# Host-side rearrangement of expert_v into contiguous half-width chunks, and the load of those chunks in the expert loop

A Trainium2 kernel in raw Bass, reviewed for correctness before it was run.

## The reference

~~~python
import jax, jax.numpy as jnp
from jax import lax
import numpy as np
D_MODEL = 1024
BATCH = 1
SEQ = 1024
DEPTH = 1
ATT_HEADS = 8
ATT_HEAD_DIM = 64
ATT_WIDTH = ATT_HEADS * ATT_HEAD_DIM
Q_BLOCK = 128
FORGET_BIAS_CENTER = 2.0
GM_GROUPS = 4
GM_GROUP_DIM = 128
GM_WIDTH = GM_GROUPS * GM_GROUP_DIM
GM_CHUNK = 128
PEER_HEADS = 8
PEER_KEY_DIM = 256
PEER_HALF = PEER_KEY_DIM // 2
N_KEYS = 128
N_EXPERTS = N_KEYS * N_KEYS
PEER_TOPK = 16
PEER_TOK_BLOCK = 128
IN_COLS = 3 * ATT_WIDTH + ATT_HEADS + 2 * GM_WIDTH + 2 * D_MODEL
SPLIT_POINTS = (ATT_WIDTH, 2 * ATT_WIDTH, 3 * ATT_WIDTH, 3 * ATT_WIDTH + ATT_HEADS,
                3 * ATT_WIDTH + ATT_HEADS + 2 * GM_WIDTH,
                3 * ATT_WIDTH + ATT_HEADS + 2 * GM_WIDTH + D_MODEL)
EPS = 1e-6
kernel_name = "fox_gmlp_peer_adaln_hybrid"
def rmsnorm(x, g):
    xf = x.astype(jnp.float32)
    y = xf * lax.rsqrt(jnp.mean(xf * xf, axis=-1, keepdims=True) + EPS)
    return (y * g.astype(jnp.float32)).astype(x.dtype)
def layernorm(x, g):
    xf = x.astype(jnp.float32)
    mu = jnp.mean(xf, axis=-1, keepdims=True)
    var = jnp.mean(jnp.square(xf - mu), axis=-1, keepdims=True)
    return ((xf - mu) * lax.rsqrt(var + EPS) * g.astype(jnp.float32)).astype(x.dtype)
def modulate(h, shift, scale):
    return h * (1.0 + scale[:, None, :]) + shift[:, None, :]
def fox_attention(q, k, v, log_f):
    B, S, H, Dh = q.shape
    nb = S // Q_BLOCK
    cum = jnp.cumsum(log_f.astype(jnp.float32), axis=1)
    cum_k = jnp.transpose(cum, (0, 2, 1))
    k_pos = jnp.arange(S)
    q_blocks = q.reshape(B, nb, Q_BLOCK, H, Dh).transpose(1, 0, 2, 3, 4)
    cq_blocks = cum_k.reshape(B, H, nb, Q_BLOCK).transpose(2, 0, 1, 3)
    starts = jnp.arange(nb) * Q_BLOCK
    scale = ATT_HEAD_DIM ** -0.5
    def one_block(args):
        q_blk, cq_blk, start = args
        s = jnp.einsum('bqhd,bkhd->bhqk', q_blk, k).astype(jnp.float32) * scale
        s = s + cq_blk[..., :, None] - cum_k[..., None, :]
        q_pos = start + jnp.arange(Q_BLOCK)
        causal = q_pos[:, None] >= k_pos[None, :]
        s = jnp.where(causal[None, None], s, -jnp.inf)
        p = jax.nn.softmax(s, axis=-1).astype(v.dtype)
        return jnp.einsum('bhqk,bkhd->bqhd', p, v)
    out = lax.map(one_block, (q_blocks, cq_blocks, starts))
    return out.transpose(1, 0, 2, 3, 4).reshape(B, S, H * Dh)
def gmlp_spatial_gating(z, ln_g, w_s, b_s):
    B, S, _ = z.shape
    u, v = jnp.split(z, 2, axis=-1)
    v = layernorm(v, ln_g)
    nc = S // GM_CHUNK
    v = v.reshape(B, nc, GM_CHUNK, GM_GROUPS, GM_GROUP_DIM)
    tril = jnp.tril(jnp.ones((GM_CHUNK, GM_CHUNK), dtype=bool))
    w = jnp.where(tril[None], w_s, jnp.zeros_like(w_s))
    mixed = jnp.einsum('gts,bcsgd->bctgd', w, v) + b_s.T[None, None, :, :, None]
    return u * mixed.reshape(B, S, GM_WIDTH)
def peer(h, w_query, sub_keys, expert_u, expert_v):
    B, S, D = h.shape
    n = B * S
    hf = h.reshape(n, D)
    q = (hf @ w_query).reshape(n, PEER_HEADS, 2, PEER_HALF)
    scores = jnp.einsum('nhpd,hpkd->nhpk', q, sub_keys).astype(jnp.float32)
    s_top, i_top = lax.top_k(scores, PEER_TOPK)
    cand_s = (s_top[:, :, 0, :, None] + s_top[:, :, 1, None, :]).reshape(n, PEER_HEADS, PEER_TOPK * PEER_TOPK)
    cand_i = (i_top[:, :, 0, :, None] * N_KEYS + i_top[:, :, 1, None, :]).reshape(n, PEER_HEADS, PEER_TOPK * PEER_TOPK)
    best_s, best_pos = lax.top_k(cand_s, PEER_TOPK)
    idx = jnp.take_along_axis(cand_i, best_pos, axis=-1)
    gates = jax.nn.softmax(best_s, axis=-1).astype(h.dtype)
    nblk = n // PEER_TOK_BLOCK
    def one_block(args):
        h_blk, idx_blk, g_blk = args
        u = jnp.take(expert_u, idx_blk, axis=0)
        act = jax.nn.gelu(jnp.einsum('thkd,td->thk', u, h_blk))
        vv = jnp.take(expert_v, idx_blk, axis=0)
        return jnp.einsum('thk,thkd->td', g_blk * act, vv)
    out = lax.map(one_block, (hf.reshape(nblk, PEER_TOK_BLOCK, D),
                              idx.reshape(nblk, PEER_TOK_BLOCK, PEER_HEADS, PEER_TOPK),
                              gates.reshape(nblk, PEER_TOK_BLOCK, PEER_HEADS, PEER_TOPK)))
    return out.reshape(B, S, D)
def setup_inputs(seed: int = 0) -> dict:
    key = jax.random.key(seed)
    ks = jax.random.split(key, 20)
    nrm = jax.random.normal
    L, D = DEPTH, D_MODEL
    return {
        "x": nrm(ks[0], (BATCH, SEQ, D), jnp.float32),
        "c": nrm(ks[1], (BATCH, D), jnp.float32),
        "w_mod": nrm(ks[2], (L, D, 6 * D), jnp.float32) * (0.5 * D ** -0.5),
        "b_mod": nrm(ks[3], (L, 6 * D), jnp.float32) * 0.02,
        "norm1_g": 1.0 + 0.05 * nrm(ks[4], (L, D), jnp.float32),
        "w_in": nrm(ks[5], (L, D, IN_COLS), jnp.float32) * D ** -0.5,
        "b_forget": FORGET_BIAS_CENTER + 0.5 * nrm(ks[6], (L, ATT_HEADS), jnp.float32),
        "ln_v_g": 1.0 + 0.05 * nrm(ks[7], (L, GM_WIDTH), jnp.float32),
        "w_spatial": nrm(ks[8], (L, GM_GROUPS, GM_CHUNK, GM_CHUNK), jnp.float32) * GM_CHUNK ** -0.5,
        "b_spatial": 1.0 + 0.1 * nrm(ks[9], (L, GM_GROUPS, GM_CHUNK), jnp.float32),
        "w_branch_a": nrm(ks[10], (L, ATT_WIDTH, D), jnp.float32) * ATT_WIDTH ** -0.5,
        "w_branch_b": nrm(ks[11], (L, GM_WIDTH, D), jnp.float32) * GM_WIDTH ** -0.5,
        "w_out": nrm(ks[12], (L, D, D), jnp.float32) * D ** -0.5,
        "norm2_g": 1.0 + 0.05 * nrm(ks[13], (L, D), jnp.float32),
        "w_query": nrm(ks[14], (L, D, PEER_HEADS * PEER_KEY_DIM), jnp.float32) * D ** -0.5,
        "sub_keys": nrm(ks[15], (L, PEER_HEADS, 2, N_KEYS, PEER_HALF), jnp.float32) * PEER_HALF ** -0.5,
        "expert_u": nrm(ks[16], (L, N_EXPERTS, D), jnp.float32) * D ** -0.5,
        "expert_v": nrm(ks[17], (L, N_EXPERTS, D), jnp.float32) * PEER_HEADS ** -0.5,
        "final_g": 1.0 + 0.05 * nrm(ks[18], (D,), jnp.float32),
    }
def reference(x, c, w_mod, b_mod, norm1_g, w_in, b_forget, ln_v_g, w_spatial, b_spatial,
              w_branch_a, w_branch_b, w_out, norm2_g, w_query, sub_keys, expert_u, expert_v,
              final_g):
    B, S, D = x.shape
    for l in range(DEPTH):
        mod = jax.nn.silu(c) @ w_mod[l] + b_mod[l]
        sh1, sc1, g1, sh2, sc2, g2 = jnp.split(mod, 6, axis=-1)
        h = modulate(rmsnorm(x, norm1_g[l]), sh1, sc1)
        proj = h @ w_in[l]
        q, k, v, f_logit, z, gate_a, gate_b = jnp.split(proj, SPLIT_POINTS, axis=-1)
        log_f = jax.nn.log_sigmoid(f_logit + b_forget[l])
        y_a = fox_attention(q.reshape(B, S, ATT_HEADS, ATT_HEAD_DIM),
                            k.reshape(B, S, ATT_HEADS, ATT_HEAD_DIM),
                            v.reshape(B, S, ATT_HEADS, ATT_HEAD_DIM), log_f)
        y_b = gmlp_spatial_gating(jax.nn.gelu(z), ln_v_g[l], w_spatial[l], b_spatial[l])
        merged = (jax.nn.sigmoid(gate_a) * (y_a @ w_branch_a[l])
                  + jax.nn.sigmoid(gate_b) * (y_b @ w_branch_b[l]))
        x = x + g1[:, None, :] * (merged @ w_out[l])
        h2 = modulate(rmsnorm(x, norm2_g[l]), sh2, sc2)
        x = x + g2[:, None, :] * peer(h2, w_query[l], sub_keys[l], expert_u[l], expert_v[l])
    return rmsnorm(x, final_g)
_drawn_inputs = setup_inputs
def setup_inputs(seed=0):
    import zlib
    import numpy as np
    out = dict(_drawn_inputs(seed))
    spreads = {}
    factors = {'b_mod': 3.358,
     'norm1_g': 4.522,
     'b_forget': 2.716,
     'ln_v_g': 8.0,
     'b_spatial': 4.318,
     'norm2_g': 14.066}
    for name, (base, spread) in spreads.items():
        noise = np.random.default_rng([zlib.crc32(name.encode()), seed]).standard_normal(out[name].shape)
        drawn = base * np.exp(spread * noise) if base else spread * noise
        out[name] = __import__('jax').numpy.asarray(drawn.astype(out[name].dtype))
    for name, factor in factors.items():
        out[name] = (out[name] * factor).astype(out[name].dtype)
    return out
~~~

## The kernel before

This version passed the check below.

Parts that the change does not touch are left out, as marked.

~~~python
from contextlib import ExitStack
import concourse.bass as bass
from concourse import mybir
F32 = mybir.dt.float32
F32R = mybir.dt.float32r
BF16 = mybir.dt.bfloat16
F16 = mybir.dt.float16
U32 = mybir.dt.uint32
ALU = mybir.AluOpType
ACT = mybir.ActivationFunctionType
AX = mybir.AxisListType
P = 128
D = 1024
SEQ = 1024
KD = D // P
TT = SEQ // P
HALF = 512
NH, DH = 8, 64
AW = NH * DH
GG, GD = 4, 128
GW = GG * GD
PH, TOPK, NKEYS = 8, 16, 128
PHALF = 128
NEXP = NKEYS * NKEYS
EPS = 1e-6
CW = 256
COL_K, COL_V, COL_F = AW, 2 * AW, 3 * AW
COL_U = 3 * AW + NH
COL_GV = COL_U + GW
COL_GATE = COL_U + 2 * GW
GATHERED = 3
DENSE = SEQ - GATHERED * P
HD = DENSE // 2
NEG = -1e30
LOWEST = -3.0e38
KB = 1024
BASE = 20992
RETRIEVE = "retrieve"
KEEP = 16512
class Core:
    def __init__(self, nc, ctx):
# ... lines 42 to 44 left out
        self.psum = ctx.enter_context(nc.psum_tensor("psum", [P, 8, HALF], F32))
        self.bank = [self.psum[:, n, :] for n in range(8)]
    def sem(self, name, lasting=False):
        stack, sems = {False: (self.early, self.early_sems), RETRIEVE: (self.second, self.second_sems)}.get(lasting, (None, None))
        s = (stack or self.ctx).enter_context(self.nc.semaphore(name))
# ... lines 50 to 76 left out
    def dram(self, name, shape, dt=F32):
        return self.nc.dram_tensor(name, shape, dt, kind="Internal").ap()
# ... lines 79 to 90 left out
class WeightRing:
# ... lines 92 to 107 left out
    def split_hi(self, nc, act, s, i, unit, parts=1):
        act.wait_ge(self.loaded[s], (i + 1) * 16 * parts)
        act.wait_ge(self.products, unit + 1)
        nc.scalar.activation(self.halves[s].hi[:], self.raw[s][:], ACT.Copy).then_inc(self.hi_done[s], 1)
    def split_lo(self, unit_of, eng, s, i, unit):
        eng.wait_ge(self.hi_done[s], i + 2)
# ... lines 114 to 133 left out
def split(nc, hi, lo, src):
    nc.vector.tensor_copy(hi, src)
    nc.vector.drain()
    return nc.vector.tensor_tensor(lo, src, hi.bitcast(F32), ALU.subtract)
def finish_mod(nc, dve, t, columns, a, b, g, first, end, scale, shift):
    cols = slice(first * KD, end * KD)
    nc.vector.tensor_tensor(t.mod[:, cols], columns, t.b_mod[:, cols], ALU.add)
# ... lines 141 to 171 left out
class Begin:
    def __init__(self, nc, core, t, ring, sk, w_query, sub_keys, h):
        self.nc, self.core, self.t, self.ring, self.sk, self.w_query, self.sub_keys, self.h = nc, core, t, ring, sk, w_query, sub_keys, h
        self.sk_t = core.at("rt_sk_t", 144, [P, 2 * PH, NKEYS])
# ... lines 176 to 206 left out
class Middle:
    U = 8
    NC = D // CW
    def __init__(self, nc, core, t, x, w_a, w_b, w_out, y, yb_hi, yb_lo, m, h2, x2_dram, begin):
        self.nc, self.core, self.t, self.begin = nc, core, t, begin
        self.x, self.w_a, self.w_b, self.w_out, self.x2_dram = x, w_a, w_b, w_out, x2_dram
# ... lines 213 to 250 left out
    def load_out(self, sp, c):
# ... lines 252 to 254 left out
        else:
            sp.wait_ge(self.out_hi, c - 1)
            self.out_lo_ready(sp, c - 2)
        sp.dma_start(self.raw[c % 2][:], self.w_out[0, :, c * CW:(c + 1) * CW].rearrange("(k p) n -> p k n", p=P)).then_inc(
            self.out_loaded[c % 2], 16)
    def load_x(self, sp, tile):
# ... lines 261 to 290 left out
    def split_hi(self, act, c):
        act.wait_ge(self.loaded[c % 2], (c // 2 + 1) * 32)
        if c >= 2:
            act.wait_ge(self.products, self.U * (c - 1))
        self.nc.scalar.activation(self.halves[c % 2].hi[:], self.raw[c % 2][:], ACT.Copy).then_inc(self.hi_done, 1)
    def split_lo(self, eng, unit_of, c):
        eng.wait_ge(self.hi_done, c + 1)
# ... lines 298 to 344 left out
    def vector(self, dve):
# ... lines 346 to 379 left out
        def halve(tile):
            cols = slice(tile * P, (tile + 1) * P)
            dve.wait_ge(self.affine, tile + 1)
            split(nc, self.h2.hi[:, :, cols], self.h2.lo[:, :, cols], self.tmp[tile % 2][:]).then_inc(self.halved, 1)
        dve.wait_ge(self.g_in, 16)
        for tile in range(TT + 1):
# ... lines 386 to 458 left out
def front(nc, core, t, x, c_in, b_mod, norm1_g, norm2_g, ln_v_g, b_forget, norm, ring, ring_g, w_in, w_mod, w_spatial, b_spatial,
# ... lines 460 to 475 left out
    NSMALL = 4 * KD + 6 * KD + GG - KD
    R_B, R_1, R_2, R_L = KD, 7 * KD, 8 * KD, 9 * KD
    assert NSMALL == R_L + GG
    PIECES = [(0, HALF), (HALF, D), (D, D + HALF), (D + HALF, 2 * D - CW), (2 * D - CW, 2 * D)]
    BY_ROW, BY_COLUMN = {0: 0, 2: HALF, 4: 2 * HALF}, {1: 0, 3: HALF}
# ... lines 481 to 498 left out
    GV, F, V, LAST = at_slot["gv"], at_slot["f"], at_slot["v"], len(slots) - 1
    TILES = 4 * D // CW
# ... lines 501 to 504 left out
    QK, QK_USES, GATE_SLOTS = V + 1, 8, 2 * D // P
# ... lines 506 to 516 left out
    UNITS, LAG_TURN, LAG_WEIGH = NH * TT, 2, 3
# ... lines 518 to 529 left out
    with nc.Block() as block:
        @block.sync
        def _(sp):
# ... lines 533 to 540 left out
            sp.dma_start(rows[R_1:R_2, :], one(norm1_g)).then_inc(rows_in, 16)
            sp.dma_start(rows[R_2:R_L, :], one(norm2_g)).then_inc(rows_in, 16)
            sp.dma_start(rows[R_L:NSMALL, :], one(ln_v_g)).then_inc(rows_in, 16)
            sp.dma_start(t.b_forget[0:NH, :], b_forget.rearrange("a h -> h a")).then_inc(bf_in, 16)
# ... lines 545 to 614 left out
        def _(dve):
# ... lines 616 to 737 left out
            dve.wait_ge(summed, TILES)
            finish_mod(nc, dve, t, core.bank[7][:, 0:4 * KD], t.a2, t.b2, t.norm2_g, 2, 6, 4, 3).then_inc(gates_ready, 1)
            for j in (2, 3):
                lower_qk(LAST, j)
# ... lines 742 to 1086 left out
class Ahead:
    FIRST, IN_HEADS, IN_TAIL = 2, 6, 3
    HEADS = IN_HEADS + IN_TAIL
    EVERY = NKEYS // 8
    EXTRA = 5
    BLOCKS = EVERY + EXTRA
    def __init__(self, nc, core, t, expert_u, h):
        self.nc, self.core, self.t, self.h = nc, core, t, h
        self.u_rows = expert_u[0].rearrange("(i j) d -> j i d", j=NKEYS)
# ... lines 1096 to 1115 left out
    def load(self, sp, n, m):
        sp.wait_ge(self.turned, n * 2 + 2)
        sp.dma_start(self.un[m][:], self.u_rows[:, bass.ds(self.block(n), 1), :].rearrange("j a d -> j (a d)")).then_inc(self.un_in[m], 16)
    def store(self, sp, n, half):
        sp.wait_ge(self.gelued, n * 2 + (half + 3))
        sp.dma_start(self.dram[bass.ds(n, 1), :, half, :].rearrange("a e t -> e (a t)"), self.g[half][:]).then_inc(self.stored[half], 16)
    def turn(self, pe, n, m, pair):
        pe.wait_ge(self.un_in[m], pair * 16 + 16)
# ... lines 1124 to 1168 left out
def retrieve(nc, core, t, ring, begin, w_query, h, pick_i, pick_j, gate, ahead, h_rows):
# ... lines 1170 to 1173 left out
    NSUM, ROUND = TOPK + 7 * 8 + 8, 1.5 * 2.0 ** 23
# ... lines 1175 to 1189 left out
    HB = P // 2
# ... lines 1191 to 1195 left out
    U = 4
    JOBS, FIRST_JOB = ahead.IN_HEADS, ahead.FIRST
    with nc.Block() as block:
# ... lines 1199 to 1315 left out
        def _(act):
# ... lines 1317 to 1372 left out
            for k in range(ahead.IN_TAIL):
# ... lines 1374 to 1376 left out
                for n in range(2 * k, 2 * k + 2):
                    act.wait_ge(h_turned, n + 1)
                    nc.scalar.activation(h_rows[:, n // 2, (n % 2) * HALF:(n % 2 + 1) * HALF], core.bank[4 + n % 2], ACT.Copy).then_inc(h_copied, 1)
                if k == 0:
                    one_hot(PH - 2)
# ... lines 1382 to 1386 left out
        def _(dve):
# ... lines 1388 to 1487 left out
            LAST = PH - 1
# ... lines 1489 to 1499 left out
class Scatter:
    G = 16
    def __init__(self, nc, core, t, ahead):
        self.nc, self.core, self.t, self.ahead = nc, core, t, ahead
        G, B = self.G, t.WB
# ... lines 1505 to 1508 left out
        self.gp = [core.at(f"sc_g{k}", 176 + 2 * k, [P, SEQ], F16) for k in range(2)]
        self.iota = core.at("sc_iota", 196, [P, NKEYS, 2], F16)
        places = [*range(140, 172, 4)]
        self.hot_j = [core.at(f"sc_hj{s}", places.pop(), [P, G // 2, NKEYS, 2], F16) for s in range(2)]
        self.hot_i, hot_g0, hot_g1 = ([core.at(f"sc_{n}{s}", places.pop(), [P, G // 2, NKEYS, 2], F16) for s in range(2)]
                                      for n in ("hi", "hg", "hl"))
        self.hot_g = [hot_g0, hot_g1]
        self.w = [core.at(f"sc_w{s}", 64 * s, [P, NKEYS, B]) for s in range(2)]
        self.copied, self.hot_dve, self.placed, self.evicted = (core.sem(f"sc_{n}") for n in ("copied", "hot_dve", "placed", "evicted"))
        self.stored = core.sems("sc_stored", 2)
    GATE_SCALE = 2.0 ** 15
    def prepare(self, pick_i, pick_j, gate, g_row, g_gate):
        nc, core, t = self.nc, self.core, self.t
        turned, iota_done, rounded = core.sem("sc_turned"), core.sem("sc_iota_done"), core.sem("sc_rounded")
        left = core.psum[:, 4:6, :].rearrange("p b n -> p (b n)")
        with nc.Block() as block:
            @block.gpsimd
            def _(pool):
                nc.gpsimd.iota(self.iota[:], pattern=[[1, NKEYS], [0, 2]], base=0, channel_multiplier=0,
                               allow_small_or_imprecise_dtypes=True).then_inc(iota_done, 1)
                pool.wait_ge(iota_done, 1)
# ... lines 1530 to 1545 left out
            def _(dve):
                for g in range(GATHERED):
                    tile = TT - GATHERED + g
                    nc.vector.scalar_tensor_tensor(out=g_row[:, :, g], in0=pick_i[:, tile, :], scalar=float(NKEYS),
                                                   in1=pick_j[:, tile, :], op0=ALU.mult, op1=ALU.add)
                    nc.vector.tensor_copy(g_gate[:, :, g], gate[:, tile, :])
                dve.wait_ge(rounded, 1)
                nc.vector.scalar_tensor_tensor(out=self.gp[1][:], in0=left, scalar=self.GATE_SCALE, in1=self.gp[0][:],
# ... lines 1554 to 1557 left out
    def pairs(self, v, g):
        return v[:, g * self.G:(g + 1) * self.G].rearrange("p (a b) -> p a b", b=2).unsqueeze(2).to_broadcast(
            [P, self.G // 2, NKEYS, 2])
    def vector(self, dve, then):
        nc = self.nc
        keys = self.iota[:].unsqueeze(1).to_broadcast([P, self.G // 2, NKEYS, 2])
        for g in range(self.GROUPS):
            s = g % 2
# ... lines 1566 to 1611 left out
                act.wait_ge(self.copied, 4 * g + q + 1)
                b0 = (g % self.NG) * self.G + q * 4
                self.nc.scalar.activation(self.w[s][:, :, b0:b0 + 4], self.core.bank[4 + q].rearrange("p (t j) -> p j t", t=4), ACT.Copy,
                                          scale=1.0 / self.GATE_SCALE).then_inc(self.evicted, 1)
            k = g // 3
            if k < self.JOBS and g % 3 < 2:
                ahead.gelu(act, self.job(k)[0], g % 3)
            if k + 1 < self.JOBS and g % 3 >= 1:
                (ahead.upper if g % 3 == 1 else ahead.lower)(act, *self.job(k + 1))
            if g == self.GROUPS - 1:
                act.wait_ge(self.evicted, 4 * self.GROUPS)
                self.store(act, self.TILES - 1)
            then(g)
    def store(self, eng, tile):
        eng.dma_start(self.t.w_dram[:, :, tile:tile + 1, :].rearrange("c j b n -> j c (b n)"),
                      self.w[tile % 2][:].rearrange("p (c e) t -> p c (e t)", e=2)).then_inc(self.stored[tile % 2], 16)
    def sync(self, sp, then):
        ahead = self.ahead
        for k in range(3):
            ahead.load(sp, *self.job(k))
        for g in range(self.GROUPS):
            tile, k = g // self.NG, g // 3
            if k < self.JOBS and g % 3 < 2:
                ahead.store(sp, self.job(k)[0], g % 3)
            if k + 3 < self.JOBS and g % 3 == 1:
                ahead.load(sp, *self.job(k + 3))
            if g % self.NG == self.NG - 1 and tile < self.TILES - 1:
                sp.wait_ge(self.evicted, 4 * (g + 1))
                self.store(sp, tile)
            then(g)
    def stored_all(self, eng):
        for s in range(2):
            eng.wait_ge(self.stored[s], self.TILES // 2 * 16)
def experts(nc, core, t, expert_u, expert_v, h, h_rows, acc, g_row, g_gate, ahead, scatter, end):
    PRIME = 24
    NSTEP = NKEYS // 2
    NB = DENSE // t.WB
    NKEPT = 4
    KEPT = NKEPT // 2
    NU = DENSE // P - KEPT
    PERIOD = 4
    PER = 4 * PERIOD - 2
    ROWS = 2 * GATHERED
    SLOTS = 2 * ROWS
    un = core.at("ex_un", 188, [P, 2, D])
    vn = core.at("ex_vn", 164, [P, 4, HALF])
    vh = Halves(core, "ex_v", 172, 180, [P, 4, HALF])
    w = [core.at(f"ex_w{s}", 84 + 5 * s, [P, NB, 2 * t.WB]) for s in range(2)]
    act_out = [core.at(f"ex_g{s}", 196 + 1.25 * s, [P, HD]) for s in range(2)]
    c_hi_at, c_lo_at = ([[core.at(f"ex_c_{n}{s}{e}", kb, [P, DENSE], F32R) for e, kb in enumerate(kbs)] for s, kbs in enumerate(sets)]
                        for n, sets in (("hi", ((64, 66.5), (74, 76.5), (0, 2.5))), ("lo", ((69, 71.5), (79, 81.5), (5, -3.875)))))
    pre = [core.at(f"ex_pre{k}", kb, [P, HD]) for k, kb in enumerate((-1.375, 94))]
    first_out = [[core.at(f"ex_first{j}{n}", kb + 1.25 * n, [P, HD]) for n in range(4)] for j, kb in enumerate((180, 172))]
    FIRST_TURN = scatter.GROUPS - scatter.NG
    FIRST_PARTS = ((1, 2), (3, 4), (5, 6, 7), (8, 9), (10, 11), (12, 13), (14, 15, 16), (17, 18), (19, 20), (21, 22), (23, 24, 25), (26, 27))
    PEELED = len(FIRST_PARTS) // PERIOD
    u_row = [core.at(f"ex_u_row{k}", 140 + 4 * k, [P, D]) for k in range(3)]
    v_row = [core.at(f"ex_v_row{k}", 152 + 4 * k, [P, D]) for k in range(3)]
    row = [core.at(f"ex_row{s}", 199.5 + s / 16, [P, 2 * ROWS], U32) for s in range(3)]
    dot, act_dot, coef = (core.at(f"ex_{n}", 199.6875 + k / 16, [P, ROWS]) for k, n in enumerate(("dot", "act_dot", "coef")))
    u_rows = expert_u[0].rearrange("(i j) d -> j i d", j=NKEYS)
    v_rows = expert_v[0].rearrange("(i j) d -> j i d", j=NKEYS)
    gates = g_gate[:].rearrange("p n g -> p (n g)")
    un_in, vn_in, w_in = core.sem("ex_un_in"), core.sem("ex_vn_in"), core.sems("ex_w_in", 2)
    u_row_in, v_row_in = core.sems("ex_u_row_in", 3), core.sems("ex_v_row_in", 3)
    turned, u_hi, u_lo, v_hi, v_lo, hidden, gelued, weighed, c_hi, c_lo, summed, added = (
        core.sem(f"ex_{n}") for n in ("turned", "u_hi", "u_lo", "v_hi", "v_lo", "hidden", "gelued", "weighed", "c_hi", "c_lo",
                                      "summed", "added"))
    row_used, dotted, dot_gelued, pre_in, cleared, indexed, carried = (
        core.sem(f"ex_{n}") for n in ("row_used", "dotted", "dot_gelued", "pre_in", "cleared", "indexed", "carried"))
    g_rows = g_row[:].rearrange("p n g -> p (n g)")
    LATE = NSTEP // PERIOD - 1 - ahead.EXTRA
    LATE_BEFORE = {2: 8, 3: 12, 4: 14, 5: 18, 6: 20}
    late = [False]
    def units(j):
        return 2 if j % PERIOD == PERIOD - 1 or late[0] and j == PERIOD + 1 else 4
    def before(i, j, n):
        if late[0]:
            return i * (PER - 2) + (2 * LATE + LATE_BEFORE[j] + n)
        return i * PER + (j // PERIOD * PER + 4 * (j % PERIOD) + n)
    def periods(eng, first, last):
        for start, end, is_late in ((first, LATE, False), (LATE, last, True)):
            late[0] = is_late
            with eng.Fori(start, end) as i:
                yield i
    def c_set(j):
        return 1 if j % 2 else j % PERIOD
    def x(j, n, first=False):
        if first:
            return first_out[j][n]
        return act_out[n % 2] if n < 2 or j % 2 == 0 else pre[n % 2]
    def v_flat(v):
        return v[:].rearrange("p (k a) n -> p k (a n)", a=2)
    def order(turns):
        return [("turn", 0), ("share", 0), ("turn", 1), ("kept", 0), ("turn", 2), ("share", 1), ("turn", 3), ("kept", 1), ("share", 2)
                ] if turns == 4 else [("turn", 0), ("share", 0), ("turn", 1), ("kept", 0), ("share", 1), ("kept", 1), ("share", 2)
                ] if turns == 2 else [("share", 0), ("kept", 0), ("share", 1), ("kept", 1), ("share", 2)]
    def rows_in(c, k):
        return c * 32 + 16 * (k // 3 + 1)
    def ut(hh, e, k, n=1):
        at = slice(DENSE + e * P, DENSE + (e + 1) * P)
        return hh[:, k, at] if n == 1 else hh[:, k:k + n, at]
    def load_u(sp, i, j, first=False):
        c, n = i * PERIOD + j, units(j) // 2
        if not first:
            sp.wait_ge(turned, before(i, j, PRIME))
        sp.dma_start(un[:, 0:n, :], u_rows[:, bass.ds(c * 2, n), :]).then_inc(un_in, 16)
    def load_v(sp, i, j):
        sp.wait_ge(v_hi, i * PERIOD + (j + PRIME))
        sp.wait_ge(v_lo, i * PERIOD + (j + PRIME))
        sp.dma_start(vn[:], v_rows[:, bass.ds(i * (2 * PERIOD) + j // 2 * 4, 4), j % 2 * HALF:(j % 2 + 1) * HALF]).then_inc(vn_in, 16)
    def load_w(sp, c, s):
        sp.wait_ge(weighed, c * 4 + (PRIME - 4))
        sp.dma_start(w[s][:].rearrange("p b n -> p (b n)"),
                     t.w_dram[bass.ds(c, 1)].rearrange("c j b n -> j (c b n)")).then_inc(w_in[s], 16)
    def load_pre(sp, i, second=False):
        sp.wait_ge(c_lo, i * (4 * PERIOD) + ((16 if second else 8) + PRIME))
        n = i + (ahead.EVERY - LATE) if second else i
        for half in range(2):
            sp.dma_start(pre[half][:], ahead.dram[bass.ds(n, 1), :, half, :].rearrange("a e t -> e (a t)")).then_inc(pre_in, 16)
    NI = NSTEP // PERIOD - 1
    ALL_HIDDEN = NI * PER - 2 * ahead.EXTRA + PER + PRIME
    def bank_plan():
        plan, at = [], 0
        for j in range(PERIOD):
            hides = [(at + n) % 4 for n in range(units(j + 2))]
            at += len(hides)
            banks = {"turn": [], "share": []}
            for kind, _ in order(units(j + 3)):
                if kind != "kept":
                    banks[kind].append(at % 4)
                    at += 1
            plan.append((hides, banks["turn"], banks["share"]))
        assert at % 4 == 0
        return plan
    PLANS = [bank_plan()]
    late[0] = True
    PLANS.append(bank_plan())
    late[0] = False
    assert PLANS[0][0] == PLANS[1][0]
    FIRST_HIDE, FIRST_TURN_BANKS, FIRST_SHARE_BANKS = PLANS[0][0]
    def bank_of(kind, j):
        return PLANS[late[0]][j % PERIOD][("hide", "turn", "share").index(kind)]
    LAST_SHARE_BANKS, at = {0: FIRST_SHARE_BANKS}, units(2) + units(3) + NU
# ... lines 1756 to 1759 left out
    SECOND_BANKS = (1, 3, 0, 2)
    with nc.Block() as block:
        @block.sync
        def _(sp):
            late[0] = False
            def among(g):
                if g == FIRST_TURN - scatter.NG - 1:
                    load_u(sp, 0, 0, True)
                if g == scatter.GROUPS - 1:
                    load_u(sp, 0, 1)
            scatter.sync(sp, among)
            sp.wait_ge(scatter.placed, scatter.GROUPS)
            scatter.stored_all(sp)
            load_w(sp, 0, 0)
            load_w(sp, 1, 1)
# ... lines 1775 to 1791 left out
            sp.wait_ge(hidden, ALL_HIDDEN)
            end.sync(sp)
        @block.gpsimd
        def _(pool):
            u_all, v_all = expert_u[0], expert_v[0]
            def gather(all_rows, to, s, col, done):
                nc.gpsimd.indirect_dma_start(to[:], None, all_rows, bass.IndirectOffsetOnAxis(row[s][:, col:col + 1], 0)).then_inc(done, 16)
            def refill(c, s, slot, all_rows, to, col, done):
                pool.wait_ge(row_used, c * SLOTS + slot)
# ... lines 1801 to 1804 left out
            def rows(c, s, last=False):
# ... lines 1806 to 1808 left out
                for k in range(3):
                    if not last:
                        refill(c, s, 2 * k + 7, u_all, u_row, ROWS + k, u_row_in)
                    refill(c, s, 2 * k + 8, v_all, v_row, 3 + k, v_row_in)
            pool.wait_ge(scatter.placed, scatter.GROUPS)
            pool.wait_ge(indexed, 1)
            pool.sem_inc(carried, 1)
# ... lines 1816 to 1823 left out
        def _(pe):
# ... lines 1825 to 1883 left out
            def among(g):
# ... lines 1885 to 1889 left out
                elif g > FIRST_TURN:
                    if g == FIRST_TURN + 1:
                        u_split(0, 0)
                    hide(g - FIRST_TURN - 1, g - FIRST_TURN - 1)
            scatter.tensor(pe, among)
            hide(3, 3)
            for j in range(2):
# ... lines 1897 to 1905 left out
            LATEST = [(0, ("turn", 2, 2)), (1, ("share", -1, 1)), (2, ("turn", 2, 3)), (3, ("share", -1, 2))]
# ... lines 1907 to 1915 left out
        def _(act):
# ... lines 1917 to 1926 left out
            def split_v(c):
                act.wait_ge(vn_in, c * 16 + 16)
                act.wait_ge(summed, c * NU + PRIME)
                nc.scalar.activation(vh.hi[:], vn[:], ACT.Copy).then_inc(v_hi, 1)
            def split_last_v():
                act.wait_ge(vn_in, NSTEP * 16)
                act.wait_ge(hidden, ALL_HIDDEN)
                nc.scalar.activation(h.hi[:, 0:2, :], v_flat(vn), ACT.Copy).then_inc(v_hi, 1)
            def first_gelu(j, n):
                act.wait_ge(hidden, 4 * j + n + 1 + PRIME)
# ... lines 1937 to 1956 left out
            def indices(c, s, n=2 * ROWS):
                nc.scalar.activation(row[s][:, 0:n], g_rows[:, bass.ds(c * ROWS, n)], ACT.Copy).then_inc(indexed, 1)
            def prepare_rows(r, half, s, n=2 * ROWS):
                gelu_dots(r, half)
# ... lines 1961 to 1980 left out
            def among(g):
                if g == FIRST_TURN:
                    split_u(0, 0, range(4))
                elif g > FIRST_TURN:
                    if g == scatter.GROUPS - 1:
                        indices(0, 2)
                        indices(0, 0)
                    first_gelu(0, g - FIRST_TURN - 1)
            scatter.scalar(act, among)
            first_gelu(0, 3)
            split_u(0, 1, range(4))
# ... lines 1992 to 2013 left out
            split_last_v()
            end.scalar(act)
        @block.vector
        def _(dve):
# ... lines 2018 to 2027 left out
            def split_v(c):
                dve.wait_ge(v_hi, c + (1 + PRIME))
                nc.vector.tensor_tensor(vh.lo[:], vn[:], vh.hi[:].bitcast(F32), ALU.subtract).then_inc(v_lo, 1)
            def row_dot(c, k):
                dve.wait_ge(u_row_in[k % 3], rows_in(c, k))
                nc.vector.tensor_tensor_reduce(out=u_row[k % 3][:], in0=u_row[k % 3][:], in1=h_rows[:, k % 3, :], scale=1.0,
                                               scalar=0.0, op0=ALU.mult, op1=ALU.add, accum_out=dot[:, k:k + 1]).then_inc(row_used, 1)
                if k % 3 == 2:
                    dve.drain().then_inc(dotted, 1)
            def row_add(c, k):
                if k % 3 == 0:
                    dve.wait_ge(dot_gelued, c * 2 + (k // 3 + 1))
                    nc.vector.tensor_tensor(coef[:, k:k + 3], act_dot[:, k:k + 3], gates[:, bass.ds(c * ROWS + k, 3)], ALU.mult)
                    dve.drain()
                to = acc[:, DENSE // P + k % 3, :]
                dve.wait_ge(v_row_in[k % 3], rows_in(c, k))
                nc.vector.scalar_tensor_tensor(out=to, in0=v_row[k % 3][:], scalar=coef[:, k:k + 1], in1=to,
# ... lines 2045 to 2067 left out
            def shares(i, j, banks, turns, part=None):
                c, done = i * PERIOD + j, 0
                for kind, n in order(len(turns)):
                    if kind == "turn":
                        split_u(i, j + 3, n, turns[n])
                    elif kind == "share" and j >= 0:
                        to = acc[:, KEPT + n, j % 2 * HALF:(j % 2 + 1) * HALF]
                        dve.wait_ge(summed, c * NU + (n + 1 + PRIME))
                        nc.vector.tensor_tensor(to, core.bank[banks[n]], to, ALU.add).then_inc(added, 1)
# ... lines 2077 to 2090 left out
            def among(g):
                if g == FIRST_TURN + 1:
                    for q in range(4):
                        split_u(0, 0, q, q)
            scatter.vector(dve, among)
            dve.wait_ge(scatter.evicted, 4 * scatter.GROUPS)
            nc.vector.memset(core.psum[:, 4:8, :].rearrange("p b n -> p (b n)"), 0.0).then_inc(cleared, 1)
            dve.wait_ge(scatter.stored[0], scatter.TILES // 2 * 16)
            nc.vector.memset(acc[:, KEPT:TT, :].rearrange("p t d -> p (t d)"), 0.0)
            for q in range(4):
                split_u(0, 1, q, q)
# ... lines 2102 to 2146 left out
            dve.wait_ge(v_hi, NSTEP + PRIME)
            nc.vector.tensor_tensor(h.lo[:, 0:2, :], v_flat(vn), h.hi[:, 0:2, :].bitcast(F32), ALU.subtract).then_inc(v_lo, 1)
            shares(NI, 2, LAST_SHARE_BANKS[2], ())
            def add_last(n):
                to = acc[:, KEPT + n, HALF:D]
                dve.wait_ge(summed, (NSTEP - 1) * NU + (n + 1 + PRIME))
                nc.vector.tensor_tensor(to, core.bank[LAST_SHARE_BANKS[PERIOD - 1][n]], to, ALU.add).then_inc(added, 1)
            end.vector(dve, add_last)
class Finish:
    ORDER = (5, 6, 7, 2, 3, 4, 0, 1)
    LOADS = (0, 2, 3, 5, 6, 8)
    ADDS = {2: (0,), 3: (1,), 4: (2,)}
    def __init__(self, nc, core, t, final_g, acc, out):
        self.nc, self.core, self.t, self.final_g, self.acc, self.out = nc, core, t, final_g, acc, out
        self.xs = [core.at(f"fi_xs{n}", kb, [P, size, D]) for n, (kb, size) in enumerate(((40, 6), (104, 2)))]
        self.g2, self.fg = core.at("fi_g2", 112, [P, D]), core.at("fi_fg", 116, [P, D])
# ... lines 2163 to 2170 left out
    def sync(self, sp):
        sp.dma_start(self.g2[:], self.t.gate_rows[1:2, :].to_broadcast([P, D])).then_inc(self.g_in[0], 16)
        for load, (k, end) in enumerate(zip(self.LOADS, self.LOADS[1:])):
            c, n = self.ORDER[k], end - k
            src = self.t.x2_dram[c * P:(c + n) * P, :]
            sp.dma_start(self.x(k, n), src if n == 1 else src.rearrange("(t p) d -> p t d", p=P)).then_inc(self.x_in[load], 16)
        sp.dma_start(self.fg[:], self.final_g.rearrange("(a d) -> a d", a=1).to_broadcast([P, D])).then_inc(self.g_in[1], 16)
        for k, c in enumerate(self.ORDER):
            sp.wait_ge(self.normed, k + 1)
            sp.dma_start(self.out[0, c * P:(c + 1) * P, :], self.x(k)).then_inc(self.stored, 16)
        sp.wait_ge(self.stored, TT * 16)
    def vector(self, dve, add_last):
        nc, acc = self.nc, self.acc
        def total(k):
            c = self.ORDER[k]
            moe = self.core.psum[:, 4 + 2 * c:6 + 2 * c, :].rearrange("p b n -> p (b n)") if c < 2 else acc[:, c, :]
            nc.vector.tensor_tensor(acc[:, c, :], moe, self.g2[:], ALU.mult)
            for n in self.ADDS.get(k, ()):
                add_last(n)
            dve.drain()
            dve.wait_ge(self.x_in[max(n for n, at in enumerate(self.LOADS) if at <= k)], 16)
            nc.vector.tensor_tensor(self.x(k), self.x(k), acc[:, c, :], ALU.add).then_inc(self.summed, 1)
        def average(k):
            dve.wait_ge(self.squared, k + 1)
            nc.vector.tensor_scalar(self.ss[:, k:k + 1], self.ss[:, k:k + 1], 1.0 / D, EPS, ALU.mult, ALU.add).then_inc(self.averaged, 1)
        def norm(k):
            dve.wait_ge(self.rooted, k + 1)
            nc.vector.reciprocal(self.inv[:, k:k + 1], self.root[:, k:k + 1])
            if k == 0:
                dve.wait_ge(self.g_in[1], 16)
            dve.drain()
            nc.vector.scalar_tensor_tensor(out=self.x(k), in0=self.x(k), scalar=self.inv[:, k:k + 1], in1=self.fg[:],
                                           op0=ALU.mult, op1=ALU.mult).then_inc(self.normed, 1)
        dve.wait_ge(self.g_in[0], 16)
        for k in range(TT + 3):
            if k < TT:
                total(k)
            if 2 <= k < TT + 2:
                average(k - 2)
            if k >= 3:
                norm(k - 3)
    def scalar(self, act):
        for k in range(TT + 1):
            if k < TT:
                act.wait_ge(self.summed, k + 1)
                if k:
                    act.drain()
                self.nc.scalar.activation(self.squares[:], self.x(k), ACT.Square, accum_out=self.ss[:, k:k + 1])
                act.drain().then_inc(self.squared, 1)
            if k:
                act.wait_ge(self.averaged, k)
                self.nc.scalar.activation(self.root[:, k - 1:k], self.ss[:, k - 1:k], ACT.Sqrt).then_inc(self.rooted, 1)
def decoder_layer(nc, x, c, w_mod, b_mod, norm1_g, w_in, b_forget, ln_v_g, w_spatial, b_spatial, w_branch_a, w_branch_b,
          w_out, norm2_g, w_query, sub_keys, expert_u, expert_v, final_g, out):
    with ExitStack() as ctx:
        core = Core(nc, ctx)
        t = core
        t.ident, t.ident_bf = core.keep("ident", [P, P]), core.keep("ident_bf", [P, P], BF16)
        t.mask, t.tri = core.keep("mask", [P, P], BF16), core.keep("tri", [P, P])
        t.minus = core.keep("minus", [P, P], F32R)
        t.iota16 = core.keep("iota16", [P, TOPK])
        t.cols, t.b_forget = core.keep("cols", [P, 80]), core.keep("b_forget_col", [P, 1])
        t.a1, t.b1, t.a2, t.b2 = (core.keep(n, [P, KD]) for n in ("a1", "b1", "a2", "b2"))
        t.lnv = core.keep("lnv", [P, GG])
        t.silu_c, t.mod = core.keep("silu_c", [P, KD]), core.keep("mod", [P, 6 * KD])
        t.b_mod, t.norm1_g, t.norm2_g = t.cols[:, KD:7 * KD], t.cols[:, 7 * KD:8 * KD], t.cols[:, 8 * KD:9 * KD]
        t.gate_rows = core.dram("gate_rows", [2, D])
        t.qk_dram, t.gate_dram = core.dram("qk_dram", [2, 2 * AW, SEQ]), core.dram("gate_dram", [2 * D, SEQ])
        h1 = Halves(core, "h1", 0, 32, [P, KD, SEQ])
        xs = core.at("xs1", 128, [P, TT, D])
        norm1 = Norm(core, "n1", xs, 160, 96, 195, 203)
        ring = WeightRing(core, "pj", (112, 120), (128, 136), (144, 152))
        ring_g = WeightRing(core, "gt", (112, 116), (136, 140), (152, 156), P, 1)
        u_t = core.at("u_t", 64, [P, GG, SEQ])
        gv = core.at("gv", 80, [P, TT, GW])
        yb_hi, yb_lo = core.at("yb_hi", 64, [P, GG, SEQ], F32R), core.at("yb_lo", 80, [P, TT, GW], F32R)
        v = core.at("v", 96, [P, TT, AW])
        t.decay_dram = core.dram("decay_dram", [NH, SEQ])
        y = Halves(core, "y", 0, 16, [P, AW // P, SEQ])
        m = Halves(core, "m", 32, 96, [P, KD, SEQ])
        h2 = Halves(core, "h2", 32, 96, [P, KD, SEQ])
        t.x2_dram = core.dram("x2_dram", [SEQ, D])
        ring_q = WeightRing(core, "rt", (160, 8), (168, 24), (176, 72), lasting=RETRIEVE)
        sk = core.at("rt_sk", 195, [P, 2 * PH, PHALF])
        begin = Begin(nc, core, t, ring_q, sk, w_query, sub_keys, h2)
        middle = Middle(nc, core, t, x[0], w_branch_a, w_branch_b, w_out, y, yb_hi, yb_lo, m, h2, t.x2_dram, begin)
        def retrieve_ahead(sp):
            sp.wait_ge(middle.out_products, len(middle.order))
            ring_q.load(sp, 1, 0, [(0, w_query[0, :, CW:2 * CW])], ahead=True)
        front(nc, core, t, x, c, b_mod, norm1_g, norm2_g, ln_v_g, b_forget, norm1, ring, ring_g, w_in, w_mod, w_spatial, b_spatial,
              h1, u_t, gv, v, yb_hi, yb_lo, y, middle, retrieve_ahead)
        pick_i, pick_j, gate = (core.at(f"pick{k}", 184 + 4 * k, [P, TT, P]) for k in range(3))
        ahead = Ahead(nc, core, t, expert_u, h2)
        ahead.place_heads()
        h_rows = core.at("h_rows", 128, [P, GATHERED, D])
        retrieve(nc, core, t, ring_q, begin, w_query, h2, pick_i, pick_j, gate, ahead, h_rows)
        core.end_early()
        ahead.place_scatter()
        t.WB = 64
        t.w_dram = core.dram("w_dram", [NKEYS // 2, P, DENSE // t.WB, 2 * t.WB])
        g_row, g_gate = core.at("g_row", 200, [P, P, GATHERED]), core.at("g_gate", 201.5, [P, P, GATHERED])
        scatter = Scatter(nc, core, t, ahead)
        scatter.prepare(pick_i, pick_j, gate, g_row, g_gate)
        core.end_second()
        acc = core.at("acc", 0, [P, TT, D])
        end = Finish(nc, core, t, final_g, acc, out)
        experts(nc, core, t, expert_u, expert_v, h2, h_rows, acc, g_row, g_gate, ahead, scatter, end)
_INS = ["x", "c", "w_mod", "b_mod", "norm1_g", "w_in", "b_forget", "ln_v_g", "w_spatial", "b_spatial", "w_branch_a",
        "w_branch_b", "w_out", "norm2_g", "w_query", "sub_keys", "expert_u", "expert_v", "final_g"]
def kernel(**inputs):
    import numpy as np
    import concourse.bacc as bacc
    from concourse.bass_utils import run_bass_kernel_spmd
    nc = bacc.Bacc("TRN2", target_bir_lowering=False, num_devices=1)
    arrays, args = {}, {}
    for name in _INS:
        a = np.ascontiguousarray(inputs[name])
        arrays[f"in_{name}"] = a
        args[name] = nc.dram_tensor(f"in_{name}", a.shape, mybir.dt.from_np(a.dtype), kind="ExternalInput").ap()
    out = nc.dram_tensor("out_dram", (1, SEQ, D), F32, kind="ExternalOutput").ap()
    decoder_layer(nc, out=out, **args)
    r = run_bass_kernel_spmd(nc, [arrays], core_ids=[0])
    return r.results[0]["out_dram"]
~~~

## The change

The expert loop loads `vn`, four blocks of 128 expert rows at half the model width, once per step. Taken from `expert_v` directly, each partition gathers four separate 2 KiB runs. The change builds a second input on the host, `expert_v_halves` of shape (64, 128, 4, 512), in which the chunk of step c is one contiguous region with 8 KiB per partition. `load_v` then indexes that array by `i * PERIOD + j`, while the gathered rows keep using the original `expert_v`.

~~~diff
--- before.py
+++ after.py
@@ -1641,9 +1641,9 @@
             then(g)
     def stored_all(self, eng):
         for s in range(2):
             eng.wait_ge(self.stored[s], self.TILES // 2 * 16)
-def experts(nc, core, t, expert_u, expert_v, h, h_rows, acc, g_row, g_gate, ahead, scatter, end):
+def experts(nc, core, t, expert_u, expert_v, expert_v_halves, h, h_rows, acc, g_row, g_gate, ahead, scatter, end):
     PRIME = 24
     NSTEP = NKEYS // 2
     NB = DENSE // t.WB
     NKEPT = 4
@@ -1669,9 +1669,8 @@
     v_row = [core.at(f"ex_v_row{k}", 152 + 4 * k, [P, D]) for k in range(3)]
     row = [core.at(f"ex_row{s}", 199.5 + s / 16, [P, 2 * ROWS], U32) for s in range(3)]
     dot, act_dot, coef = (core.at(f"ex_{n}", 199.6875 + k / 16, [P, ROWS]) for k, n in enumerate(("dot", "act_dot", "coef")))
     u_rows = expert_u[0].rearrange("(i j) d -> j i d", j=NKEYS)
-    v_rows = expert_v[0].rearrange("(i j) d -> j i d", j=NKEYS)
     gates = g_gate[:].rearrange("p n g -> p (n g)")
     un_in, vn_in, w_in = core.sem("ex_un_in"), core.sem("ex_vn_in"), core.sems("ex_w_in", 2)
     u_row_in, v_row_in = core.sems("ex_u_row_in", 3), core.sems("ex_v_row_in", 3)
     turned, u_hi, u_lo, v_hi, v_lo, hidden, gelued, weighed, c_hi, c_lo, summed, added = (
@@ -1718,9 +1717,9 @@
         sp.dma_start(un[:, 0:n, :], u_rows[:, bass.ds(c * 2, n), :]).then_inc(un_in, 16)
     def load_v(sp, i, j):
         sp.wait_ge(v_hi, i * PERIOD + (j + PRIME))
         sp.wait_ge(v_lo, i * PERIOD + (j + PRIME))
-        sp.dma_start(vn[:], v_rows[:, bass.ds(i * (2 * PERIOD) + j // 2 * 4, 4), j % 2 * HALF:(j % 2 + 1) * HALF]).then_inc(vn_in, 16)
+        sp.dma_start(vn[:], expert_v_halves[bass.ds(i * PERIOD + j, 1)].rearrange("c p a n -> p (c a) n")).then_inc(vn_in, 16)
     def load_w(sp, c, s):
         sp.wait_ge(weighed, c * 4 + (PRIME - 4))
         sp.dma_start(w[s][:].rearrange("p b n -> p (b n)"),
                      t.w_dram[bass.ds(c, 1)].rearrange("c j b n -> j (c b n)")).then_inc(w_in[s], 16)
@@ -2220,9 +2219,9 @@
             if k:
                 act.wait_ge(self.averaged, k)
                 self.nc.scalar.activation(self.root[:, k - 1:k], self.ss[:, k - 1:k], ACT.Sqrt).then_inc(self.rooted, 1)
 def decoder_layer(nc, x, c, w_mod, b_mod, norm1_g, w_in, b_forget, ln_v_g, w_spatial, b_spatial, w_branch_a, w_branch_b,
-          w_out, norm2_g, w_query, sub_keys, expert_u, expert_v, final_g, out):
+          w_out, norm2_g, w_query, sub_keys, expert_u, expert_v, final_g, expert_v_halves, out):
     with ExitStack() as ctx:
         core = Core(nc, ctx)
         t = core
         t.ident, t.ident_bf = core.keep("ident", [P, P]), core.keep("ident_bf", [P, P], BF16)
@@ -2273,9 +2272,9 @@
         scatter.prepare(pick_i, pick_j, gate, g_row, g_gate)
         core.end_second()
         acc = core.at("acc", 0, [P, TT, D])
         end = Finish(nc, core, t, final_g, acc, out)
-        experts(nc, core, t, expert_u, expert_v, h2, h_rows, acc, g_row, g_gate, ahead, scatter, end)
+        experts(nc, core, t, expert_u, expert_v, expert_v_halves, h2, h_rows, acc, g_row, g_gate, ahead, scatter, end)
 _INS = ["x", "c", "w_mod", "b_mod", "norm1_g", "w_in", "b_forget", "ln_v_g", "w_spatial", "b_spatial", "w_branch_a",
         "w_branch_b", "w_out", "norm2_g", "w_query", "sub_keys", "expert_u", "expert_v", "final_g"]
 def kernel(**inputs):
     import numpy as np
@@ -2286,8 +2285,11 @@
     for name in _INS:
         a = np.ascontiguousarray(inputs[name])
         arrays[f"in_{name}"] = a
         args[name] = nc.dram_tensor(f"in_{name}", a.shape, mybir.dt.from_np(a.dtype), kind="ExternalInput").ap()
+    halves = np.asarray(inputs["expert_v"])[0].reshape(NKEYS, NKEYS // 4, 4, 2, HALF).transpose(1, 3, 0, 2, 4)
+    arrays["in_expert_v_halves"] = np.ascontiguousarray(halves).reshape(NKEYS // 2, P, 4, HALF)
+    args["expert_v_halves"] = nc.dram_tensor("in_expert_v_halves", (NKEYS // 2, P, 4, HALF), F32, kind="ExternalInput").ap()
     out = nc.dram_tensor("out_dram", (1, SEQ, D), F32, kind="ExternalOutput").ap()
     decoder_layer(nc, out=out, **args)
     r = run_bass_kernel_spmd(nc, [arrays], core_ids=[0])
     return r.results[0]["out_dram"]
~~~

## The check

The check is the build for the chip, then a run in the instruction-level simulator with its race detector on. The run must end, and the outputs must be finite and agree with the reference within bounds. The ways it can end:

A. it passes
B. a data race: two accesses to the same memory (SBUF, PSUM or DRAM) that nothing orders, a PSUM bank conflict among them
C. a semaphore race: a wait that different increments can meet, or an increment or clear that is not ordered with a wait and can change what the wait sees
D. deadlock or hang: instructions wait on each other for ever, whether the build finds the cycle, the simulator stops, or the run times out
E. NaN or inf turns up in an output or on the way
F. wrong values: finite, but they differ from the reference by more than the check allows
G. a read of memory that was never written or still holds another tile's data, or an access out of bounds
H. the build refuses the kernel: no space, an operand or instruction that the hardware rules do not allow, or a check of the builder such as low-precision accumulation
I. the chip stops the program with an error

## The review, before the run

**Layout of the new input (highest risk).** The old load used `expert_v[0].rearrange("(i j) d -> j i d", j=NKEYS)`, so expert e = i·128 + j, with j on the partition and i sliced. The slice started at `i * (2 * PERIOD) + j // 2 * 4`. With loop trip i, step j and c = 4i + j, that is 4·(c//2), and the half is c % 2. The old contents were therefore:

vn[p, a, n] = V[(4·(c//2) + a)·128 + p, (c%2)·512 + n].

The new array is `.reshape(NKEYS, NKEYS // 4, 4, 2, HALF).transpose(1, 3, 0, 2, 4)`. The reshape splits the expert index as e = x·128 + y·4 + z. Here x is the first key, and (y, z) together are the second key. After the transpose the axes are (y, half, x, z, n), reshaped to chunk 2y + half, partition x, block z. The new contents are:

vn[p, a, n] = V[p·128 + 4·(c//2) + a, (c%2)·512 + n].

The two keys have changed places. For c = 0, p = 1, a = 0 the old load fetched row 1 and the new load fetches row 128. For c = 2, p = 0, a = 0 the old row is 512 and the new row is 4. The rows agree only where both keys are equal, which is 128 of 16384 experts.

Nothing else was swapped to match:
- `u_rows` still has `"(i j) d -> j i d"`, so `un` keeps the second key on partitions and blocks c·2 of the first key.
- `t.w_dram` is still loaded as `"c j b n -> j (c b n)"`, again with j on partitions.
- The coefficients `c_hi`/`c_lo` are per partition j, and the `share` product contracts that partition with `vh`.

Each activation for expert (i, j) is thus multiplied by the V row of expert (j, i). The matching layout would be `reshape(NKEYS // 4, 4, NKEYS, 2, HALF).transpose(0, 3, 2, 1, 4)`. Both 128-sized axes have the same extent, so the shapes agree and nothing complains.

**Size of the effect.** The dense path covers DENSE = 1024 − 3·128 = 640 tokens. The other 384 use `indirect_dma_start` on the untouched `expert_v[0]` and stay right. `norm2_g` is scaled by about 14, so the PEER term is comparable with or larger than the residual after `g2`. A different random V row per expert is no rounding matter, and the final rmsnorm does not hide it.

**Chunk index and bounds.** c runs over 0..63 and the array has `NKEYS // 2` = 64 chunks. The half order, c % 2 = j % 2, matches. No access leaves the array.

**Access pattern.** `"c p a n -> p (c a) n"` merges a size-1 dim with `a`. The same form already builds in `load_w` (`"c j b n -> j (c b n)"`). The result is [128, 4, 512], which equals `vn`.

**Semaphores.** There is still one DMA per call with `.then_inc(vn_in, 16)`, behind the same waits on `v_hi` and `v_lo`. The count c·16 + 16 in `split_v` is unchanged, as is NSTEP·16 = 1024 in `split_last_v`.

**Reuse of `vn`.** The waits on both splits still precede the overwrite. No SBUF address moved, and no PSUM bank is touched.

**Races in DRAM.** The new tensor is an external input that is only read.

**Plumbing.** `decoder_layer` is called by keyword, and `args["expert_v_halves"]` supplies the new parameter. The array goes into `arrays` under the same tensor name. `v_rows` was removed, and its only visible use was in `load_v`.

**NaN or unwritten memory.** All values are finite and all of `vn` is written.

The place that deserves the least trust is the reshape/transpose of `halves` in `kernel`.

A 3%, B 0.5%, C 0.5%, D 0.5%, E 0.5%, F 93%, G 0.5%, H 1%, I 0.5%.

Forecast: F.

## The result

The version gave wrong values.

~~~text
output 0 (1, 1024, 1024): relative error 5.094e-01 (under 2e-2 is asked for); farthest at (0, 256, 694): -6.4592061042785645 for 2.8771469593048096
~~~

## The repair

A later version passed the same check. Against the failing version:

~~~diff
--- before.py
+++ after.py
@@ -2280,16 +2280,16 @@
     import numpy as np
     import concourse.bacc as bacc
     from concourse.bass_utils import run_bass_kernel_spmd
     nc = bacc.Bacc("TRN2", target_bir_lowering=False, num_devices=1)
     arrays, args = {}, {}
     for name in _INS:
         a = np.ascontiguousarray(inputs[name])
         arrays[f"in_{name}"] = a
         args[name] = nc.dram_tensor(f"in_{name}", a.shape, mybir.dt.from_np(a.dtype), kind="ExternalInput").ap()
-    halves = np.asarray(inputs["expert_v"])[0].reshape(NKEYS, NKEYS // 4, 4, 2, HALF).transpose(1, 3, 0, 2, 4)
+    halves = np.asarray(inputs["expert_v"])[0].reshape(NKEYS // 4, 4, NKEYS, 2, HALF).transpose(0, 3, 2, 1, 4)
     arrays["in_expert_v_halves"] = np.ascontiguousarray(halves).reshape(NKEYS // 2, P, 4, HALF)
     args["expert_v_halves"] = nc.dram_tensor("in_expert_v_halves", (NKEYS // 2, P, 4, HALF), F32, kind="ExternalInput").ap()
     out = nc.dram_tensor("out_dram", (1, SEQ, D), F32, kind="ExternalOutput").ap()
     decoder_layer(nc, out=out, **args)
     r = run_bass_kernel_spmd(nc, [arrays], core_ids=[0])
     return r.results[0]["out_dram"]
~~~

## Why

The fault is one host line in `kernel`: `halves = np.asarray(inputs["expert_v"])[0].reshape(NKEYS, NKEYS // 4, 4, 2, HALF).transpose(1, 3, 0, 2, 4)`.

The old load fixed the meaning of `vn`. It viewed the table with `"(i j) d -> j i d"`, so expert e = i·128 + j, with j on the partition. It took four values of i from `i * (2 * PERIOD) + j // 2 * 4`, where i and j are now the loop variables. With c = 4i + j that start is 4·(c // 2), and the half is c % 2. So `vn[p, a, n]` held row (4·(c // 2) + a)·128 + p, column (c % 2)·512 + n.

The failing line splits the 16384 rows as x·128 + y·4 + z, with x of extent 128, y of 32 and z of 4. After the transpose and the second reshape, chunk 2y + half holds x on the partition and z as the block. So `vn[p, a, n]` held row p·128 + 4·(c // 2) + a. The two 128-valued keys are exchanged.

For c = 0, p = 1, a = 0 the kernel wanted row 1 and received row 128. The rows agree only where both keys are equal, which is 128 experts of 16384.

The rest of the dense path kept its layout. `u_rows` is still `"(i j) d -> j i d"` and `load_w` still uses `"c j b n -> j (c b n)"`. The coefficient of expert (i, j) therefore met the V row of expert (j, i). Both keys run over 128 values and the total size is the same, so no shape check could object. Every value is a finite element of `expert_v`, which gives a wrong number and not NaN.

The farthest element in the message, (0, 256, 694), is at token 256. The dense path covers tokens 0 to 639, since DENSE = 1024 − 3·128. Column 694 lies in the second half, so it was filled from odd chunks. The place fits the explanation.

The repair changes that line only, to `.reshape(NKEYS // 4, 4, NKEYS, 2, HALF).transpose(0, 3, 2, 1, 4)`. The rows are now split as (4y + z)·128 + p and the axes ordered (y, half, p, z, n). Chunk 2y + half, partition p, block z is then row (4y + z)·128 + p, exactly the old contents. This cures the fault, and that version passed the same check.

The new parameter, the `load_v` index `bass.ds(i * PERIOD + j, 1)`, the rearrange `"c p a n -> p (c a) n"` and the waits on `v_hi` and `v_lo` are the same in the passing version, so they have nothing to do with it.

The evidence does not show how the error spreads over tokens. The gathered tokens 640 to 1023 read the untouched `expert_v[0]` and should be right, but no run above reports them. The norm behind 5.094e-01 is not stated either, so that figure cannot be derived exactly.

## On a chip

A chip would give the same wrong sums, because the permutation is made by NumPy on the host before any instruction runs and the DMA only copies what it is given. This rests on the code; no chip run is shown. The fault itself involves no ordering and would raise no error.

## The review in hindsight

The review named the fault and the right letter. The deciding step was to write the contents of `vn[p, a, n]` as a row number for the old and the new load and compare them: "For c = 0, p = 1, a = 0 the old load fetched row 1 and the new load fetches row 128." It then checked that `u_rows` and `t.w_dram` had not been swapped to match, which rules out a consistent relabelling. The layout it offered is the one line the repair changed, term for term.

One support is weaker than it sounds. "the PEER term is comparable with or larger than the residual after `g2`" was argued from the factor on `norm2_g` alone, and `g2` was not estimated. If the reported relative error is a ratio of L2 norms, 0.509 over 640 wrong tokens of 1024 would put the PEER part at roughly a fifth of the output's energy in those tokens (0.509² / (2·0.625) ≈ 0.21, taking wrong and right rows as uncorrelated). On that reading, and if the two are uncorrelated, the PEER part has about half the RMS of the residual, which is at the low end of "comparable" and not "larger". The reported error is still far above 2e-2, so the forecast did not hang on it.

## What to carry to other kernels

When a load's access pattern is replaced by an array permuted on the host, write the source index of a destination element (chunk, partition, block, column) for both versions and try values where the axes differ, such as partition 1 with block 0. Shapes prove nothing when two exchanged axes have the same extent, as the two 128-valued keys had here. Then check that every operand contracted with the moved one still uses the same order on the partitions and the blocks.
